# A change to a kernel

A Trainium2 kernel in raw Bass. Each change is traced through the code before it is run; then its result is given, and at the end why.

## The inputs

From the reference program:

~~~python
D_MODEL = 1024
BATCH = 1
SEQ = 256
DEPTH = 2
CHUNK = 64
HEAD_DIM = 64
ATT_HEADS = 8
ATT_KV_HEADS = 2
ATT_GROUP = ATT_HEADS // ATT_KV_HEADS
WINDOW = 128
WIN_CHUNKS = WINDOW // CHUNK
RET_HEADS = 4
RET_QK_DIM = 64
RET_V_DIM = 128
D_ATT = ATT_HEADS * HEAD_DIM
D_KV = ATT_KV_HEADS * HEAD_DIM
D_RQK = RET_HEADS * RET_QK_DIM
D_RET = RET_HEADS * RET_V_DIM
D_MIX = D_ATT + D_RET
D_IN = D_ATT + 2 * D_KV + 2 * D_RQK + 2 * D_RET
SPLIT_POINTS = [D_ATT, D_ATT + D_KV, D_ATT + 2 * D_KV, D_ATT + 2 * D_KV + D_RQK,
                D_ATT + 2 * D_KV + 2 * D_RQK, D_ATT + 2 * D_KV + 2 * D_RQK + D_RET]
N_BUCKETS = 32
MAX_DISTANCE = 128
D_FF = 2816
N_EXPERTS = 8
TOP_K = 2
N_DENSE = (DEPTH + 1) // 2
N_MOE = DEPTH // 2
EPS = 1e-6
NEG = -1e30
kernel_name = "hybrid_swa_sink_retention_moe_block"
f32 = jnp.float32
_drawn_inputs = setup_inputs
def setup_inputs(seed: int = 0) -> dict:
    key = jax.random.key(seed)
    ks = jax.random.split(key, 16)
    nrm = lambda k, shape, scale: jax.random.normal(k, shape, f32) * scale
    return {
        "x": nrm(ks[0], (BATCH, SEQ, D_MODEL), 1.0),
        "ln_mix": 1.0 + nrm(ks[1], (DEPTH, D_MODEL), 0.02),
        "w_in": nrm(ks[2], (DEPTH, D_MODEL, D_IN), D_MODEL ** -0.5),
        "w_out": nrm(ks[3], (DEPTH, D_MIX, D_MODEL), D_MIX ** -0.5),
        "rel_bias_table": nrm(ks[4], (N_BUCKETS, ATT_HEADS), 0.5),
        "sinks": nrm(ks[5], (DEPTH, ATT_HEADS), 1.0),
        "ln_ffn": 1.0 + nrm(ks[6], (DEPTH, D_MODEL), 0.02),
        "ffn_w_gate": nrm(ks[7], (N_DENSE, D_MODEL, D_FF), D_MODEL ** -0.5),
        "ffn_w_up": nrm(ks[8], (N_DENSE, D_MODEL, D_FF), D_MODEL ** -0.5),
        "ffn_w_down": nrm(ks[9], (N_DENSE, D_FF, D_MODEL), D_FF ** -0.5),
        "router_w": nrm(ks[10], (N_MOE, D_MODEL, N_EXPERTS), D_MODEL ** -0.5),
        "exp_w_gate": nrm(ks[11], (N_MOE, N_EXPERTS, D_MODEL, D_FF), D_MODEL ** -0.5),
        "exp_w_up": nrm(ks[12], (N_MOE, N_EXPERTS, D_MODEL, D_FF), D_MODEL ** -0.5),
        "exp_w_down": nrm(ks[13], (N_MOE, N_EXPERTS, D_FF, D_MODEL), D_FF ** -0.5),
        "ln_final": 1.0 + nrm(ks[14], (D_MODEL,), 0.02),
    }
def setup_inputs(seed=0):
    import zlib
    import numpy as np
    out = dict(_drawn_inputs(seed))
    spreads = {}
    factors = {'sinks': 3.158, 'ln_final': 2.878}
    for name, (base, spread) in spreads.items():
        noise = np.random.default_rng([zlib.crc32(name.encode()), seed]).standard_normal(out[name].shape)
        drawn = base * np.exp(spread * noise) if base else spread * noise
        out[name] = __import__('jax').numpy.asarray(drawn.astype(out[name].dtype))
    for name, factor in factors.items():
        out[name] = (out[name] * factor).astype(out[name].dtype)
    return out
~~~

## The kernel

This version passes the check below. Parts that the changes do not touch are left out, as marked.

~~~python
from contextlib import ExitStack
import numpy as np
import concourse.bass as bass
from concourse import mybir
F32 = mybir.dt.float32
F32R = mybir.dt.float32r
I32 = mybir.dt.int32
ALU = mybir.AluOpType
ACT = mybir.ActivationFunctionType
AX = mybir.AxisListType.X
P = 128
SEQ, D_MODEL, DEPTH = 256, 1024, 2
TT = SEQ // P
DK = D_MODEL // P
CHUNK, HEAD_DIM = 64, 64
NCH = SEQ // CHUNK
ATT_HEADS, KV_HEADS = 8, 2
PAIRS = ATT_HEADS // 2
RET_HEADS, RET_V = 4, 128
D_ATT = ATT_HEADS * HEAD_DIM
D_IN = 2304
COL_K, COL_V = 512, 640
COL_RQ, COL_RV, COL_RG = 768, 1280, 1792
N_BUCKETS, MAX_DISTANCE = 32, 128
D_FF = 2816
N_EXPERTS = 8
N_PAIRS = N_EXPERTS // 2
EPS = 1e-6
NEG = -1e30
REL = 192
UNIT = 2048
ALIGN = 128
PIECE = UNIT // 2
RING = 11
HIGHS, LOWS = 6, 3
IN_N = 256
IN_UNITS = D_IN // IN_N
OUT_UNITS = DK // 2
FC = 256
NJ = D_FF // FC
FT = D_FF // P
GU_UNITS = 2 * NJ
DOWN_UNITS = FT // 2
FFN_UNITS = GU_UNITS + DOWN_UNITS
FFN_PIECES = 2 * FFN_UNITS
GU_PIECES = 2 * GU_UNITS
MIX_UNITS = IN_UNITS + OUT_UNITS
MIX_PIECES = 2 * MIX_UNITS
FRONT_UNITS = 2 * MIX_UNITS + FFN_UNITS
FRONT_PIECES = 2 * FRONT_UNITS
IN_PIECES = 2 * IN_UNITS
E_CHUNKS = [(512 * c, 512) for c in range(5)] + [(2560, 256)]
NC = len(E_CHUNKS)
GATE_WHOLE = {7: (0, 1), 23: (2, 3), 35: (4,), 43: (5,)}
UP_WHOLE = {15: (0, 1), 31: (2, 3), 39: (4,), 43: (5,)}
TURNED = {17: 0, 18: 1, 33: 2, 34: 3, 41: 4, 45: 5}
PICK_TURN = 20
WARM = 10
PROB_TURN, RET_TURN, ATT_OUT, RET_OUT, YR_TURN = 12, 13, 14, 17, 20
RET_SCORE = {15: (0, 1), 16: (2, 3)}
EXP_CHUNKS = {7: (0, 1), 8: (2, 3)}
SPREAD_BANKS = (4, 5, 6, 7)
C_ID, C_IOTA, C_TRI, C_ONE, C_DEC = 0, 128, 256, 384, 512
C_COS = C_DEC + RET_HEADS * 256
C_SIN = C_COS + TT * 64
C_RANK = C_SIN + TT * 64
C_ALL = C_RANK + TT * N_EXPERTS
CHOSEN = 1000.0
def constants():
# ... lines 70 to 82 left out
    sign = np.tile([-1.0, 1.0], 32)
# ... lines 84 to 89 left out
def bucket_rows():
    rel = np.arange(REL) - 127
    half = N_BUCKETS // 2
    exact = half // 2
    dist = np.abs(rel)
    ratio = np.log(np.maximum(dist, 1).astype(np.float32) / np.float32(exact)).astype(np.float32)
    large = exact + (ratio / np.float32(np.log(MAX_DISTANCE / exact)) * np.float32(half - exact)).astype(np.int32)
    bucket = np.where(rel > 0, half, 0) + np.where(dist < exact, dist, np.minimum(large, half - 1))
    return (np.arange(N_BUCKETS)[:, None] == bucket[None, :]).astype(np.float32)
class Chain:
    def __init__(self, eng, sem):
        self.eng, self.sem, self.n = eng, sem, 0
    def __call__(self, ins):
        self.n += 1
        ins.then_inc(self.sem, 1)
        self.eng.wait_ge(self.sem, self.n)
    def also(self, ins):
        self.n += 1
        ins.then_inc(self.sem, 1)
def trunk(nc, x, ln_mix, w_in, w_out, rel_bias_table, sinks, ln_ffn, ffn_w_gate, ffn_w_up, ffn_w_down,
          router_w, exp_w_gate, exp_w_up, exp_w_down, ln_final, consts, buckets, out):
    with ExitStack() as ctx:
        def sb(name, shape, dt=F32):
            return ctx.enter_context(nc.sbuf_tensor(name, shape, dt))
        def sem(name):
            return ctx.enter_context(nc.semaphore(name))
# ... lines 116 to 146 left out
        x_sb = sb("x_sb", [P, TT, D_MODEL])
# ... lines 148 to 151 left out
        def at(name, offset, shape, dt=F32):
            return nc.alloc_sbuf_tensor_at(name, shape, dt, offset=base_of + offset)
# ... lines 154 to 174 left out
        hdT_hi = at("hdT_hi", 0, [P, FT, SEQ], F32R)
        hdT_lo = at("hdT_lo", 22528, [P, FT, SEQ], F32R)
# ... lines 177 to 190 left out
        psum = ctx.enter_context(nc.psum_tensor("psum", [P, 8, 512], F32))
        def bank(b):
            return psum[:, b, :]
        def turned(n, k):
            b = ((0, 1, 4, 5) if n == 2 else (0, 1, 2, 3))[k // 2]
            return psum[:, b, (k % 2) * SEQ:(k % 2 + 1) * SEQ]
        def gain_of(n, k):
            col = ((n % 2) * DEPTH + n // 2) * DK + k
            return gain_col[:, col:col + 1]
        def proj_bank(layer, u, t):
            return 4 + (2 * u + t + 2 * layer) % 4
        def gate_chunk(c):
            b, col = (c % 2, 0) if c < 5 else (1, 0)
            return psum[:, b, col:col + E_CHUNKS[c][1]]
        def up_chunk(c):
            b, col = (2 + c % 2, 0) if c < 5 else (1, 256)
            return psum[:, b, col:col + E_CHUNKS[c][1]]
        def expert_products(q):
            if q < 32:
                k, first = q % 8, 2 * (q // 8 % 2)
                return [(first + h, k, slice(512 * h, 512 * (h + 1))) for h in range(2)]
            b = 0 if q < 36 else 2 if q < 40 else 1
            return [(b, 2 * (q % 4) + h, slice(512 * h, 512 * (h + 1))) for h in range(2)]
# ... lines 214 to 218 left out
        skew = nc.dram_tensor("skew", [ATT_HEADS, 64, REL], F32, kind="Internal").ap()
# ... lines 220 to 223 left out
        piece_used = sem("piece_used")
# ... lines 225 to 228 left out
        sinks_landed, product_out = sem("sinks_landed"), sem("product_out")
# ... lines 230 to 247 left out
        x_added = sem("x_added")
# ... lines 249 to 261 left out
        for layer in range(DEPTH):
# ... lines 263 to 267 left out
        def landed_by(kind):
            return 32 if kind == "gu" else 16
# ... lines 270 to 280 left out
        def high_slot(p):
            return w_hi[:, (p - FRONT_PIECES) % HIGHS, :]
        def low_slot(p):
            return w_lo[:, (p - FRONT_PIECES) % LOWS, :]
        def raw_piece(slot, half):
            return raw[:, slot, half * PIECE:(half + 1) * PIECE]
        def high_part(act, p):
            if p >= FRONT_PIECES:
                return
            if p == 0:
                act.wait_ge(first_landed, 16)
            elif p % 2 == 0 or p == 1:
                act.wait_ge(raw_landed[(p // 2) % RING], front_landed[p // 2])
            if p >= HIGHS:
                act.wait_ge(piece_used, p - HIGHS + 1)
            nc.scalar.activation(high_slot(p), raw_piece((p // 2) % RING, p % 2), ACT.Copy).then_inc(hi_made, 1)
        def low_part(eng, p):
            if p >= FRONT_PIECES:
                return
            eng.wait_ge(hi_made, p + 1)
            if p >= LOWS:
                eng.wait_ge(piece_used, p - LOWS + 1)
            eng.tensor_tensor(low_slot(p), raw_piece((p // 2) % RING, p % 2),
                              high_slot(p).bitcast(F32), ALU.subtract).then_inc(lo_vec, 1)
        def high_part_e(act, i, q):
            if q >= FFN_PIECES:
                return
            slot = e_slot[q // 2]
            if q % 2 == 0:
                act.wait_ge(raw_landed[slot], e_total[slot] * i + (front_total[slot] + e_landed[q // 2]))
            act.wait_ge(piece_used, FFN_PIECES * i + (FRONT_PIECES + q - HIGHS + 1))
            nc.scalar.activation(w_hi[:, q % HIGHS, :], raw_piece(slot, q % 2), ACT.Copy).then_inc(hi_made, 1)
        def low_part_e(eng, i, q):
            if q >= FFN_PIECES:
                return
            eng.wait_ge(hi_made, FFN_PIECES * i + (FRONT_PIECES + q + 1))
            eng.wait_ge(piece_used, FFN_PIECES * i + (FRONT_PIECES + q - LOWS + 1))
            eng.tensor_tensor(w_lo[:, q % LOWS, :], raw_piece(e_slot[q // 2], q % 2),
                              w_hi[:, q % HIGHS, :].bitcast(F32), ALU.subtract).then_inc(lo_vec, 1)
        block = ctx.enter_context(nc.Block())
        @block.sync
        def _(sp):
            def load(kind, slot, u, gate, up, down):
                if kind == "gu":
                    j, half = u // 2, u % 2
                    dst = raw[:, slot, :].rearrange("p (k g n) -> p k g n", k=4, g=2)
                    for g, w in enumerate((gate, up)):
                        src = w[half * 4 * P:(half + 1) * 4 * P, j * FC:(j + 1) * FC]
                        sp.dma_start(dst[:, :, g, :], src.rearrange("(k p) n -> p k n", p=P)).then_inc(raw_landed[slot], 16)
                else:
                    dst = raw[:, slot, :].rearrange("p (k n) -> p k n", k=2)
                    src = down[u * 2 * P:(u + 1) * 2 * P, :]
                    sp.dma_start(dst, src.rearrange("(k p) n -> p k n", p=P)).then_inc(raw_landed[slot], 16)
            def load_x(h):
                cols = slice(512 * h, 512 * (h + 1))
                sp.dma_start(x_sb[:, :, cols], x[0, :, cols].rearrange("(t p) d -> p t d", p=P)).then_inc(x_landed[h], 16)
            load_x(0)
            sp.dma_start(gain_rows[0:2 * DK, :], ln_mix.rearrange("l (k d) -> (l k) d", d=P)).then_inc(g_landed, 16)
# ... lines 339 to 407 left out
        def _(pool):
            pool.dma_start(sink_all[:], sinks.rearrange("l h -> (l h)").partition_broadcast(P)).then_inc(sinks_landed, 16)
            def rope(layer, part):
# ... lines 411 to 416 left out
                for t in range(TT):
# ... lines 418 to 426 left out
                    pool.wait_ge(pool_links, 3 * done)
                    pool.tensor_tensor(dst, dst, tmp, ALU.add).then_inc(roped, 1)
                    pool.wait_ge(roped, done)
            first = 0
            for layer in range(DEPTH):
                for s in range(MIX_PIECES):
                    if layer == 0 and s == 3:
                        pool.dma_start(rw_sb[:], router_w[0].rearrange("(k p) e -> p k e", p=P)).then_inc(rw_landed, 16)
                    if s == 5:
                        pool.wait_ge(skew_written, 16)
                        pool.wait_ge(piece_used, first + 1)
                        pool.memset(score[:, 0, :, 0:64], NEG).then_inc(pad_ready, 1)
                    if s == 7:
# ... lines 440 to 450 left out
            pool.wait_ge(gain_landed, 32)
            pool.wait_ge(x_added, n * (4 * N_EXPERTS) + 10)
            pool.tensor_tensor(xg[:, 0, :], x_sb[:, 0, :], gain_last, ALU.mult).then_inc(xg_made, 1)
        @block.scalar
        def _(act):
            high = lambda p: high_part(act, p)
            act.dma_start(cst[:, 0:P], consts[:, 0:P]).then_inc(i_landed, 16)
            act.dma_start(gain_rows[2 * DK:4 * DK, :], ln_ffn.rearrange("l (k d) -> (l k) d", d=P)).then_inc(g_landed, 16)
            act.dma_start(bucket_sb[:], buckets).then_inc(t_landed, 16)
            def norm_squares(n):
                if n == 0:
                    for h in range(2):
                        act.wait_ge(x_landed[h], 16)
                elif n < 4:
                    act.wait_ge(x_added, 4 * n)
                for t in range(TT):
                    nc.scalar.activation(squares[:, t, :], x_sb[:, t, :], ACT.Square,
                                         accum_out=ssum[:, t:t + 1]).then_inc(squared, 1)
            def norm_root(n):
                act.wait_ge(var_made, n + 1)
                nc.scalar.activation(rstd[:, 1, :], rstd[:, 0, :], ACT.Sqrt).then_inc(root_made, 1)
            def turned_high(n, tiles=range(DK)):
                for k in tiles:
                    if k % 2 == 0:
                        act.wait_ge(h_turned, 4 * n + k // 2 + 1)
                    nc.scalar.activation(aT_hi[:, k, :], turned(n, k), ACT.Copy, scale=gain_of(n, k)).then_inc(h_hi, 1)
            act.wait_ge(gain_turned, 1)
            nc.scalar.activation(gain_col[:], psum[:, 7, 2 * REL:2 * REL + 4 * DK], ACT.Copy).then_inc(gain_ready, 1)
            act.wait_ge(gain_ready, 1)
            first = 0
            for layer in range(DEPTH):
                n = 2 * layer
                turned_high(n, range(4))
                if layer == 0:
                    high(0)
                else:
                    high(first - 2 + HIGHS)
                    high(first - 1 + HIGHS)
                turned_high(n, range(4, DK))
                if layer == 0:
                    high(1)
                norm_squares(n)
                if layer == 0:
                    high(2)
                norm_root(n)
                if layer == 0:
                    act.wait_ge(rows_done, 1)
                    for b in range(2):
                        nc.scalar.activation(bias_rows[:, 2 * b:2 * b + 2, :], psum[:, 6 + b, 0:2 * REL].rearrange("p (k r) -> p k r", k=2),
                                             ACT.Copy).then_inc(rows_out, 1)
                    for p in range(3, HIGHS):
                        high(p)
                for s in range(MIX_PIECES):
                    if s < IN_PIECES and s % 2 == 1:
                        u = s // 2
                        act.wait_ge(rstd_made, n + 1)
                        act.wait_ge(piece_used, first + 2 * u + 2)
                        if u == COL_K // IN_N:
                            keys = psum[:, proj_bank(layer, u, 0), 0:128].rearrange("p (h d) -> p h d", h=KV_HEADS)
# ... lines 510 to 535 left out
                    if s == 17:
                        act.wait_ge(piece_used, first + IN_PIECES)
                        act.wait_ge(att_done, layer + 1)
                        for t in range(TT):
                            nc.scalar.activation(aT_hi[:, 0:4, t * P:(t + 1) * P], bank(t).rearrange("p (k t) -> p k t", k=4),
                                                 ACT.Copy).then_inc(ya_hi, 1)
                    if s < MIX_PIECES - 2:
                        high(first + s + HIGHS)
                    if s == RET_OUT:
                        for t in range(TT):
# ... lines 546 to 554 left out
                        nc.scalar.activation(rroot[:], rvar[:], ACT.Sqrt).then_inc(rroot_made, 1)
                    if s == YR_TURN:
                        act.wait_ge(yr_turned, layer + 1)
                        for t in range(TT):
                            nc.scalar.activation(aT_hi[:, 4:8, t * P:(t + 1) * P], bank(t).rearrange("p (k t) -> p k t", k=4),
                                                 ACT.Copy).then_inc(yr_hi, 1)
                first += MIX_PIECES
                if layer == 1:
                    break
                n = 2 * layer + 1
                turned_high(n, range(4))
                high(first - 2 + HIGHS)
                high(first - 1 + HIGHS)
                turned_high(n, range(4, DK))
                norm_squares(n)
                norm_root(n)
                def dense_high(j):
                    act.wait_ge(hid_turned, j + 1)
                    nc.scalar.activation(hdT_hi[:, 2 * j:2 * j + 2, :], bank(4 + j % 2).rearrange("p (k t) -> p k t", k=2),
                                         ACT.Copy).then_inc(hidT_hi, 1)
                for s in range(FFN_PIECES):
                    j = s // 4
                    if s < GU_PIECES and s % 4 == 3:
                        act.wait_ge(rstd_made, n + 1)
                        for t in range(TT):
                            act.wait_ge(piece_used, first + 4 * j + 4)
                            if j >= 1:
                                act.wait_ge(hid_turned, j)
# ... lines 583 to 586 left out
                    if s < FFN_PIECES - 2:
                        high(first + s + HIGHS)
                first += FFN_PIECES
            for k in (0, 1, 4, 5):
# ... lines 591 to 599 left out
            def gather_high(v, b):
                act.wait_ge(gathered, 4 * v + (b + 1))
                nc.scalar.activation(aT_hi[:, 2 * b:2 * b + 2, :], bank(b).rearrange("p (k t) -> p k t", k=2), ACT.Copy).then_inc(g_hi, 1)
            act.wait_ge(route_ready, 1)
            n_pass = act.value_load(passes_i[0:1, 0:1], min_val=1, max_val=2)
            def output_high(o):
                act.wait_ge(piece_used, FFN_PIECES * o + (FRONT_PIECES + FFN_PIECES))
                for b in range(2):
                    nc.scalar.activation(oe_hi[:, 512 * b:512 * (b + 1)], bank(6 + b), ACT.Copy).then_inc(oe_hi_made, 1)
            def act_expert(r, e):
                i, v, j = N_EXPERTS * r + e, N_PAIRS * r + e // 2, e % 2
                for q in range(HIGHS):
                    if e == 0 and q == 2:
                        for b in range(4):
# ... lines 614 to 619 left out
                for q in range(FFN_PIECES):
                    for c in GATE_WHOLE.get(q, ()):
                        act.wait_ge(piece_used, FFN_PIECES * i + (FRONT_PIECES + q + 1))
                        if c == 0:
                            act.wait_ge(rstd_e_made, v + 1)
# ... lines 625 to 636 left out
                    if j == 1 and e < N_EXPERTS - 1 and q in (57, 59):
                        gather_high(v + 1, (q - 57) // 2)
                    high_part_e(act, i, q + HIGHS)
            with act.Fori(0, n_pass) as r:
                nc.scalar.activation(table_first[:], ssum[:, 0:1], ACT.Silu)
# ... lines 642 to 645 left out
            for t in range(TT):
                act.wait_ge(x_added, n_pass * (4 * N_EXPERTS) + (12 + 2 * (t - 1)))
                nc.scalar.activation(squares[:, t, :], x_sb[:, t, :], ACT.Square, accum_out=ssum[:, t:t + 1]).then_inc(squared, 1)
                act.wait_ge(var_made, 5 + t)
                nc.scalar.activation(rstd[:, 1, t:t + 1], rstd[:, 0, t:t + 1], ACT.Sqrt).then_inc(root_made, 1)
# ... lines 651 to 654 left out
        def _(dve):
            link = Chain(dve, vec_links)
            low = lambda p: low_part(dve, p)
            def factor(var, root, scratch, fac):
                link(dve.reciprocal(fac, root))
                link(dve.tensor_tensor(scratch, fac, fac, ALU.mult))
                link(dve.tensor_tensor(scratch, scratch, var, ALU.mult))
                link(dve.tensor_scalar(scratch, scratch, -0.5, 1.5, ALU.mult, ALU.add))
                return dve.tensor_tensor(fac, fac, scratch, ALU.mult)
            def norm_var(n):
                dve.wait_ge(squared, TT * (n + 1))
                dve.tensor_scalar(rstd[:, 0, :], ssum[:], 1.0 / D_MODEL, EPS, ALU.mult, ALU.add).then_inc(var_made, 1)
            def norm_factor(n):
                dve.wait_ge(root_made, n + 1)
                factor(rstd[:, 0, :], rstd[:, 1, :], newton[:, 0, 0:2], rstd[:, 2, :]).then_inc(rstd_made, 1)
                dve.wait_ge(rstd_made, n + 1)
            def turned_low(n, tiles=range(DK)):
                for k in tiles:
                    dve.wait_ge(h_hi, DK * n + (k | 1) + 1)
                    dve.scalar_tensor_tensor(out=aT_lo[:, k, :], in0=turned(n, k), scalar=gain_of(n, k), in1=aT_hi[:, k, :].bitcast(F32),
                                             op0=ALU.mult, op1=ALU.subtract).then_inc(h_lo, 1)
            def add_to_x(n, banks, last):
                for half in range(2):
                    for t in range(TT):
                        if 2 * half + t < 3:
                            dve.wait_ge(product_out, 3 * n + 2 * half + t + 1)
                        else:
                            dve.wait_ge(piece_used, last + 1)
                        xs = x_sb[:, t, 512 * half:512 * (half + 1)]
                        dve.tensor_tensor(xs, bank(banks[2 * t + half]), xs, ALU.add).then_inc(x_added, 1)
            dve.wait_ge(t_landed, 32)
            dve.tensor_copy(table_rows[:], table_sb[:].unsqueeze(2).to_broadcast([N_BUCKETS, ATT_HEADS, 64])).then_inc(rows_ready, 1)
            dve.wait_ge(gain_ready, 1)
            first = 0
            for layer in range(DEPTH):
                n = 2 * layer
                turned_low(n, range(4))
                if layer == 0:
                    low(0)
                else:
                    low(first - 2 + LOWS)
                    low(first - 1 + LOWS)
                turned_low(n, range(4, DK))
                if layer == 0:
                    low(1)
                norm_var(n)
                if layer == 0:
                    low(2)
                norm_factor(n)
                if layer == 0:
                    dve.wait_ge(sinks_landed, 16)
                    for h in range(2):
                        rows = slice(64 * h, 64 * h + 64)
                        src = sink_all[rows, :].rearrange("p (l k h) -> p l k h", l=DEPTH, h=2)[:, :, :, h]
                        link(dve.tensor_copy(sinkc[rows, :, :], src))
                    link(dve.tensor_scalar(nsinkc[:], sinkc[:], -1.0, None, ALU.mult))
                for s in range(MIX_PIECES):
                    if s < IN_PIECES and s % 2 == 1:
                        u = s // 2
                        dve.wait_ge(rstd_made, n + 1)
                        dve.wait_ge(piece_used, first + 2 * u + 2)
                        if u == COL_K // IN_N:
                            keys = psum[:, proj_bank(layer, u, 1), 0:128].rearrange("p (h d) -> p h d", h=KV_HEADS)
# ... lines 718 to 728 left out
                    if s == 7:
                        dve.wait_ge(bias_landed, 32)
                        dve.wait_ge(pad_ready, layer + 1)
                        for c in range(NCH):
                            lo = 64 if c == 0 else 0
                            dve.wait_ge(scored, NCH * layer + c + 1)
                            link(dve.scalar_tensor_tensor(
                                out=score[:, c, :, lo:128], in0=bank(c).rearrange("p (k s) -> p k s", k=PAIRS)[:, :, lo:128],
                                scalar=HEAD_DIM ** -0.5, in1=bias[:, :, lo:128], op0=ALU.mult, op1=ALU.add))
                            cols = slice(c * PAIRS, (c + 1) * PAIRS)
                            link(dve.tensor_reduce(smax[:, cols], score[:, c, :, :], AX, ALU.max))
# ... lines 740 to 743 left out
                        dve.tensor_tensor(esink[:].rearrange("p (c k) -> p c k", c=NCH), sink,
                                          nmax[:].rearrange("p (c k) -> p c k", c=NCH), ALU.add).then_inc(esink_ready, 1)
                    if s == 9:
                        dve.wait_ge(exp_done, 17 * (layer + 1))
# ... lines 748 to 773 left out
                    if s < MIX_PIECES - 2:
                        low(first + s + LOWS)
                    if s == 17:
                        for t in range(TT):
                            dve.wait_ge(r_squared, TT * layer + t + 1)
                            link(dve.tensor_reduce(rsum[:, 4 * t:4 * t + 4], o_sq[:, t, :].rearrange("p (h e) -> p h e", e=RET_V), AX, ALU.add))
                        dve.tensor_scalar(rvar[:], rsum[:], 1.0 / RET_V, EPS, ALU.mult, ALU.add).then_inc(rvar_made, 1)
                        dve.wait_ge(swished, TT * (layer + 1))
                        for t in range(TT):
# ... lines 783 to 786 left out
                        link(factor(rvar[:], rroot[:], newton[:, 1, :], rfac[:]))
                        for t in range(TT):
                            g = proj[:, t, COL_RG:COL_RG + 512].rearrange("p (h e) -> p h e", e=RET_V)
                            r = rfac[:, 4 * t:4 * t + 4].unsqueeze(2).to_broadcast([P, RET_HEADS, RET_V])
                            dve.tensor_tensor(g, g, r, ALU.mult).then_inc(yr_made, 1)
                    if s == YR_TURN:
                        for t in range(TT):
                            dve.wait_ge(yr_hi, TT * layer + t + 1)
                            yr = slice(t * P, (t + 1) * P)
                            dve.tensor_tensor(aT_lo[:, 4:8, yr], bank(t).rearrange("p (k t) -> p k t", k=4),
                                              aT_hi[:, 4:8, yr].bitcast(F32), ALU.subtract).then_inc(yr_lo, 1)
                first += MIX_PIECES
                add_to_x(2 * layer, (4, 5, 6, 7), first - 1)
                if layer == 1:
                    break
                turned_low(2 * layer + 1, range(4))
                low(first - 2 + LOWS)
                low(first - 1 + LOWS)
                turned_low(2 * layer + 1, range(4, DK))
                n = 1
                norm_var(n)
                norm_factor(n)
                for s in range(FFN_PIECES):
                    j = s // 4
                    if s < GU_PIECES and s % 4 == 3:
                        for t in range(TT):
                            dve.wait_ge(gate_made, 2 * j + t + 1)
                            dve.scalar_tensor_tensor(out=hid_d[:, t, :], in0=psum[:, (2 * j + t) % 4, FC:2 * FC], scalar=rstd[:, 2, t:t + 1],
                                                     in1=hid_d[:, t, :], op0=ALU.mult, op1=ALU.mult).then_inc(hid_made, 1)
                    if s % 4 == 1 and 1 <= j <= NJ:
                        dve.wait_ge(hidT_hi, j)
                        cols = slice(2 * (j - 1), 2 * j)
                        dve.tensor_tensor(hdT_lo[:, cols, :], bank(4 + (j - 1) % 2).rearrange("p (k t) -> p k t", k=2),
                                          hdT_hi[:, cols, :].bitcast(F32), ALU.subtract).then_inc(hidT_lo, 1)
                    if s < FFN_PIECES - 2:
                        low(first + s + LOWS)
                first += FFN_PIECES
                add_to_x(1, (6, 7, 2, 3), first - 1)
            for k in (2, 3, 6, 7):
                dve.wait_ge(h_turned, 12 + k // 2 + 1)
                dve.tensor_scalar(rT[:, k, :], turned(3, k), gain_of(3, k), None, ALU.mult).then_inc(rT_vec, 1)
            dve.wait_ge(gain_landed, 16)
            dve.wait_ge(x_added, 12)
            for t in range(TT):
                dve.tensor_tensor(xg[:, t, :], x_sb[:, t, :], gain[:], ALU.mult).then_inc(xg_made, 1)
            link.also(dve.memset(mask3[:, 2 * N_EXPERTS:], 0.0))
            norm_var(3)
            dve.wait_ge(logits_done, 1)
            lg = psum[:, 4, 0:TT * N_EXPERTS].rearrange("p (t e) -> p t e", t=TT)
            order = cst[:, C_RANK:C_RANK + TT * N_EXPERTS].rearrange("p (t e) -> p t e", t=TT)
# ... lines 837 to 839 left out
            def wide(c):
                return c.unsqueeze(2).to_broadcast([P, TT, N_EXPERTS])
            def first_largest(values, top, hot):
                link(dve.tensor_reduce(top, values, AX, ALU.max))
                for t in range(TT):
                    step = link if t == TT - 1 else link.also
                    step(dve.scalar_tensor_tensor(out=tmp[:, t, :], in0=values[:, t, :], scalar=top[:, t:t + 1], in1=order[:, t, :],
                                                  op0=ALU.is_equal, op1=ALU.mult))
                link(dve.tensor_reduce(col, tmp, AX, ALU.max))
                link(dve.tensor_tensor(hot, tmp, wide(col), ALU.is_equal))
            first_largest(lg, top1, hot1)
            link(dve.scalar_tensor_tensor(out=rest, in0=hot1, scalar=-3e38, in1=lg, op0=ALU.mult, op1=ALU.add))
            first_largest(rest, top2, hot2)
            dve.tensor_tensor(mask, hot1, hot2, ALU.add).then_inc(mask_made, 1)
            link.also(dve.tensor_tensor(diff, top2, top1, ALU.subtract))
            norm_factor(3)
# ... lines 856 to 859 left out
            link.also(dve.tensor_reduce(passes_f[:], psum[:, 5, 16:24], AX, ALU.max))
            link(dve.scalar_tensor_tensor(out=posx[:, :, 0:8], in0=mask, scalar=CHOSEN, in1=rank, op0=ALU.mult, op1=ALU.add))
            def mark_slots(i):
                for t in range(TT):
                    for j in range(2):
                        slot = posx[:, t, i + j:i + j + 1] if isinstance(i, int) else posx[:, t, bass.ds(i + j, 1)]
                        dve.tensor_scalar(pick[:, t, j * P:(j + 1) * P], iota, slot, None, ALU.is_equal).then_inc(picked, 1)
            def gather_low(v, b):
                dve.wait_ge(g_hi, 4 * v + (b + 1))
                dve.tensor_tensor(aT_lo[:, 2 * b:2 * b + 2, :], bank(b).rearrange("p (k t) -> p k t", k=2),
                                  aT_hi[:, 2 * b:2 * b + 2, :].bitcast(F32), ALU.subtract).then_inc(g_lo, 1)
            def rstd_low(v):
                dve.wait_ge(rstd_gathered, v + 1)
                dve.tensor_copy(rstd_e[:], psum[:, 5, 300:302]).then_inc(rstd_e_made, 1)
            def output_low(o):
                for b in range(2):
                    dve.wait_ge(oe_hi_made, 2 * o + (b + 1))
                    cols = slice(512 * b, 512 * (b + 1))
                    dve.tensor_tensor(oe_lo[:, cols], bank(6 + b), oe_hi[:, cols].bitcast(F32), ALU.subtract).then_inc(oe_lo_made, 1)
            def add_output(o):
                dve.wait_ge(x_added, 4 * o + 12)
                for t in range(TT):
                    for half in range(2):
                        dve.wait_ge(spread, 4 * o + (2 * t + half + 1))
                        xs = x_sb[:, t, 512 * half:512 * (half + 1)]
                        dve.scalar_tensor_tensor(out=xs, in0=bank(SPREAD_BANKS[2 * t + half]), scalar=gatex[:, t, bass.ds(o, 1)], in1=xs,
                                                 op0=ALU.mult, op1=ALU.add).then_inc(x_added, 1)
            mark_slots(0)
            link(dve.tensor_scalar(passes_f[:], passes_f[:], float(P), 1.0, ALU.is_gt, ALU.add))
# ... lines 889 to 904 left out
            def vec_expert(r, e):
# ... lines 906 to 915 left out
                for q in range(FFN_PIECES):
                    if e > 0 and q == 3:
                        add_output(i - 1)
                    for c in UP_WHOLE.get(q, ()):
                        dve.wait_ge(piece_used, FFN_PIECES * i + (FRONT_PIECES + q + 1))
                        dve.wait_ge(e_gate, NC * i + (c + 1))
                        part = hid_e[:, c % 2, 0:E_CHUNKS[c][1]]
# ... lines 923 to 939 left out
            with dve.Fori(0, n_pass) as r:
# ... lines 941 to 948 left out
                add_output(N_EXPERTS * r + N_EXPERTS - 1)
            dve.wait_ge(x_added, n_pass * (4 * N_EXPERTS) + 12)
            dve.wait_ge(gain_landed, 32)
            for t in range(TT):
                one = slice(t, t + 1)
                dve.wait_ge(squared, 4 * TT + t + 1)
                dve.tensor_scalar(rstd[:, 0, one], ssum[:, one], 1.0 / D_MODEL, EPS, ALU.mult, ALU.add).then_inc(var_made, 1)
                dve.wait_ge(root_made, 5 + t)
                factor(rstd[:, 0, one], rstd[:, 1, one], newton[:, 0, one], rstd[:, 2, one]).then_inc(rstd_made, 1)
# ... lines 958 to 963 left out
        def _(pe):
            def turn(dst, src):
                return pe.matmul(dst, src, ident, is_transpose=True, start=True, stop=True, skip_group_check=True)
            def mm(dst, a, b, start, stop):
                return pe.matmul(dst, a, b, start=start, stop=stop, skip_group_check=True)
            def turn_h(n, halves=range(2)):
                for half in halves:
                    if n == 0:
                        pe.wait_ge(x_landed[half], 16)
                    for t in range(TT):
                        if n > 0:
                            pe.wait_ge(x_added, 4 * (n - 1) + 2 * half + t + 1)
                        for k in range(4 * half, 4 * half + 4):
                            ins = turn(turned(n, k)[:, t * P:(t + 1) * P], x_sb[:, t, k * P:(k + 1) * P])
                            if t == 1 and k % 2 == 1:
                                ins.then_inc(h_turned, 1)
                    if n == 0 and half == 0:
                        pe.wait_ge(g_landed, 32)
                        pe.matmul(psum[:, 7, 2 * REL:2 * REL + 4 * DK], gain_rows[:], ident[0:4 * DK, 0:4 * DK], is_transpose=True,
                                  start=True, stop=True, skip_group_check=True).then_inc(gain_turned, 1)
            def piece(p, products, i=None, tiles=None):
                r = p if i is not None else p - FRONT_PIECES
                high, low = w_hi[:, r % HIGHS, :], w_lo[:, r % LOWS, :]
                if i is None:
                    pe.wait_ge(hi_made, p + 1)
                else:
                    pe.wait_ge(hi_made, FFN_PIECES * i + (FRONT_PIECES + p + 1))
                for n, (dst, hi, lo, cols, start, stop) in enumerate(products):
                    if tiles:
                        pe.wait_ge(h_hi, tiles[n])
                        pe.wait_ge(h_lo, tiles[n])
                    mm(dst, hi, high[:, cols], start, False)
                    mm(dst, lo, high[:, cols], False, False)
                if i is None:
                    pe.wait_ge(lo_vec, p + 1)
                else:
                    pe.wait_ge(lo_vec, FFN_PIECES * i + (FRONT_PIECES + p + 1))
                for n, (dst, hi, lo, cols, start, stop) in enumerate(products):
                    ins = mm(dst, hi, low[:, cols], False, stop)
                ins.then_inc(piece_used, 1)
            def last_two(p, n, hi, lo, banks, ks):
                def products(low, half):
                    for j in range(2):
                        part = (w_lo[:, (p + j - FRONT_PIECES) % LOWS, :] if low else w_hi[:, (p + j - FRONT_PIECES) % HIGHS, :])
                        if half == 0:
                            pe.wait_ge(lo_vec if low else hi_made, p + j + 1)
                        for t in range(TT):
                            toks = slice(t * P, (t + 1) * P)
                            cols = slice(512 * half, 512 * (half + 1))
                            dst = bank(banks[2 * t + half])
                            ins = mm(dst, hi[:, ks[j], toks], part[:, cols], False, low and j == 1)
                            if not low:
                                ins = mm(dst, lo[:, ks[j], toks], part[:, cols], False, False)
                            elif j == 1 and 2 * half + t < 3:
                                ins.then_inc(product_out, 1)
                        if low and half == 1:
                            ins.then_inc(piece_used, 1)
                products(False, 0)
                products(True, 0)
                products(False, 1)
                turn_h(n, (0,))
                products(True, 1)
                turn_h(n, (1,))
            pe.wait_ge(i_landed, 16)
            first = 0
            turn_h(0)
            for layer in range(DEPTH):
                for s in range(MIX_PIECES - 1):
                    if s < IN_PIECES:
                        u, half = s // 2, s % 2
                        if s == 2 and layer == 0:
                            pe.wait_ge(rows_out, 2)
                        if half == 0 and u >= 2:
                            pe.wait_ge(proj_act, IN_UNITS * layer + u - 1)
                            pe.wait_ge(proj_vec, IN_UNITS * layer + u - 1)
                        prods, tiles = [], []
                        for k in range(4):
                            for t in range(TT):
                                kk = 4 * half + k
                                toks = slice(t * P, (t + 1) * P)
                                tiles.append(2 * DK * layer + kk + 1)
                                prods.append((psum[:, proj_bank(layer, u, t), 0:IN_N], aT_hi[:, kk, toks], aT_lo[:, kk, toks],
                                              slice(k * IN_N, (k + 1) * IN_N), kk == 0, kk == DK - 1))
                        piece(first + s, prods, tiles=tiles if u == 0 else None)
                    else:
                        k = s - IN_PIECES
                        if k == 0:
                            pe.wait_ge(ya_hi, TT * (layer + 1))
                            pe.wait_ge(ya_lo, TT * (layer + 1))
                            pe.wait_ge(proj_act, IN_UNITS * (layer + 1))
                            pe.wait_ge(proj_vec, IN_UNITS * (layer + 1))
                        if k == 4:
                            pe.wait_ge(yr_hi, TT * (layer + 1))
                            pe.wait_ge(yr_lo, TT * (layer + 1))
                        if k == DK - 2:
                            last_two(first + s, 2 * layer + 1, aT_hi, aT_lo, (4, 5, 6, 7), (DK - 2, DK - 1))
                            continue
                        prods = []
                        for half in range(2):
                            for t in range(TT):
                                toks = slice(t * P, (t + 1) * P)
                                prods.append((bank(4 + 2 * t + half), aT_hi[:, k, toks], aT_lo[:, k, toks],
                                              slice(512 * half, 512 * (half + 1)), k == 0, k == DK - 1))
                        piece(first + s, prods)
                    if layer == 0 and s == 0:
                        pe.wait_ge(rows_ready, 1)
# ... lines 1070 to 1141 left out
                                ins = mm(dst, s_ret[:, h, t * P:(t + 1) * P], proj[:, 0, v], True, t == 0)
                                if t == 1:
                                    ins = mm(dst, s_ret[:, h, 256:384], proj[:, 1, v], False, True)
                            ins.then_inc(r_out, 1)
                    if s == YR_TURN:
                        pe.wait_ge(yr_made, TT * (layer + 1))
                        for t in range(TT):
                            for k in range(4):
                                ins = turn(psum[:, t, k * P:(k + 1) * P], proj[:, t, COL_RG + k * P:COL_RG + (k + 1) * P])
                        ins.then_inc(yr_turned, 1)
                first += MIX_PIECES
                if layer == 1:
                    break
                for s in range(FFN_PIECES - 1):
                    j = s // 4
                    if s < GU_PIECES:
                        if s % 4 == 0 and j >= 2:
                            pe.wait_ge(hid_made, 2 * (j - 1))
                        prods, tiles = [], []
                        for t in range(TT):
                            for k in range(2):
                                kk = 2 * (s % 4) + k
                                toks = slice(t * P, (t + 1) * P)
                                tiles.append(DK + max(kk + 1, 2 * t + 2))
                                prods.append((bank((2 * j + t) % 4), aT_hi[:, kk, toks], aT_lo[:, kk, toks],
                                              slice(512 * k, 512 * (k + 1)), kk == 0, kk == DK - 1))
                        if s == 4:
                            pe.wait_ge(h_lo, 2 * DK)
                        piece(first + s, prods, tiles=tiles if j == 0 else None)
                    else:
                        ft = s - GU_PIECES
                        if ft == 0:
                            pe.wait_ge(hid_made, 2 * (NJ - 1))
                        if ft % 2 == 0:
                            pe.wait_ge(hidT_hi, ft // 2 + 1)
                            pe.wait_ge(hidT_lo, ft // 2 + 1)
                        if ft == FT - 2:
                            last_two(first + s, 2, hdT_hi, hdT_lo, (6, 7, 2, 3), (FT - 2, FT - 1))
                            continue
                        prods = []
                        for half in range(2):
                            for t in range(TT):
                                toks = slice(t * P, (t + 1) * P)
                                prods.append((bank((6, 7, 2, 3)[2 * t + half]), hdT_hi[:, ft, toks], hdT_lo[:, ft, toks],
                                              slice(512 * half, 512 * (half + 1)), ft == 0, ft == FT - 1))
                        piece(first + s, prods)
                    if s % 4 == 1 and 1 <= j <= NJ:
                        pe.wait_ge(hid_made, 2 * j)
                        if j >= 3:
                            pe.wait_ge(hidT_hi, j - 2)
                            pe.wait_ge(hidT_lo, j - 2)
                        for k in range(2):
                            for t in range(TT):
                                col = k * SEQ + t * P
                                ins = turn(psum[:, 4 + (j - 1) % 2, col:col + P], hid_d[:, t, k * P:(k + 1) * P])
                        ins.then_inc(hid_turned, 1)
# ... lines 1198 to 1230 left out
            def spread_out(o, v):
                pe.wait_ge(rstd_e_made, v + 1)
                for t in range(TT):
                    for half in range(2):
                        if t == 0:
                            pe.wait_ge(oe_hi_made, 2 * o + (half + 1))
                            pe.wait_ge(oe_lo_made, 2 * o + (half + 1))
                        cols = slice(512 * half, 512 * (half + 1))
                        b = SPREAD_BANKS[2 * t + half]
                        mm(bank(b), put[:, t * P:(t + 1) * P], oe_hi[:, cols], True, False)
                        mm(bank(b), put[:, t * P:(t + 1) * P], oe_lo[:, cols], False, True).then_inc(spread, 1)
# ... lines 1242 to 1246 left out
            def tensor_expert(r, e):
                i, v, j = N_EXPERTS * r + e, N_PAIRS * r + e // 2, e % 2
                mine = slice(j * P, (j + 1) * P)
                for q in range(FFN_PIECES):
# ... lines 1251 to 1261 left out
                    else:
# ... lines 1263 to 1265 left out
                        if ft % 4 == 0:
                            pe.wait_ge(e_hi, NC * i + (ft // 4 + 1))
                            pe.wait_ge(e_lo, NC * i + (ft // 4 + 1))
                        prods = []
                        for half in range(2):
# ... lines 1271 to 1275 left out
                    if q in TURNED:
                        c = TURNED[q]
                        pe.wait_ge(e_hid, NC * i + (c + 1))
                        if c == 0:
                            pe.wait_ge(x_added, 4 * i + 12)
                        if c >= 2:
                            pe.wait_ge(e_hi, NC * i + (c - 1))
# ... lines 1283 to 1294 left out
            with pe.Fori(0, n_pass) as r:
                with pe.If(r > 0):
                    pe.wait_ge(x_added, (4 * N_EXPERTS) * r + 12)
                    gather(4 * N_PAIRS * r + 4)
                with pe.Else():
# ... lines 1300 to 1303 left out
_INS = ["x", "ln_mix", "w_in", "w_out", "rel_bias_table", "sinks", "ln_ffn", "ffn_w_gate", "ffn_w_up", "ffn_w_down",
        "router_w", "exp_w_gate", "exp_w_up", "exp_w_down", "ln_final"]
def kernel(**inputs):
    import concourse.bacc as bacc
    from concourse.bass_utils import run_bass_kernel_spmd
    nc = bacc.Bacc("TRN2", target_bir_lowering=False, num_devices=1)
    arrays = {f"in_{name}": np.ascontiguousarray(inputs[name]) for name in _INS}
    arrays["const_tables"] = constants()
    arrays["const_buckets"] = bucket_rows()
    args = [nc.dram_tensor(name, a.shape, mybir.dt.from_np(a.dtype), kind="ExternalInput").ap() for name, a in arrays.items()]
    out = nc.dram_tensor("out", (1, SEQ, D_MODEL), F32, kind="ExternalOutput").ap()
    trunk(nc, *args, out)
    r = run_bass_kernel_spmd(nc, [arrays], core_ids=[0])
    return r.results[0]["out"]
~~~

## The check

Each version is built for the chip and then run in the instruction-level simulator with its race detector on. The run must end, and the outputs must be finite and agree with the reference within bounds. A version can fail by a data race, a semaphore race, a deadlock, NaN or inf, wrong values, a read of memory that it has not written, or a refusal by the build. The simulator fills memory that was never written with NaN and refuses most reads of bytes that still belong to an earlier tile.

## Change 1, to the kernel above

~~~diff
--- before.py
+++ after.py
@@ -485,10 +485,11 @@
                     high(0)
                 else:
                     high(first - 2 + HIGHS)
-                    high(first - 1 + HIGHS)
                 turned_high(n, range(4, DK))
                 if layer == 0:
                     high(1)
+                else:
+                    high(first - 1 + HIGHS)
                 norm_squares(n)
                 if layer == 0:
                     high(2)
@@ -564,8 +565,8 @@
                 n = 2 * layer + 1
                 turned_high(n, range(4))
                 high(first - 2 + HIGHS)
+                turned_high(n, range(4, DK))
                 high(first - 1 + HIGHS)
-                turned_high(n, range(4, DK))
                 norm_squares(n)
                 norm_root(n)
                 def dense_high(j):
@@ -673,15 +674,14 @@
                     dve.wait_ge(h_hi, DK * n + (k | 1) + 1)
                     dve.scalar_tensor_tensor(out=aT_lo[:, k, :], in0=turned(n, k), scalar=gain_of(n, k), in1=aT_hi[:, k, :].bitcast(F32),
                                              op0=ALU.mult, op1=ALU.subtract).then_inc(h_lo, 1)
-            def add_to_x(n, banks, last):
-                for half in range(2):
-                    for t in range(TT):
-                        if 2 * half + t < 3:
-                            dve.wait_ge(product_out, 3 * n + 2 * half + t + 1)
-                        else:
-                            dve.wait_ge(piece_used, last + 1)
-                        xs = x_sb[:, t, 512 * half:512 * (half + 1)]
-                        dve.tensor_tensor(xs, bank(banks[2 * t + half]), xs, ALU.add).then_inc(x_added, 1)
+            def add_to_x(n, banks, last, half):
+                for t in range(TT):
+                    if 2 * half + t < 3:
+                        dve.wait_ge(product_out, 3 * n + 2 * half + t + 1)
+                    else:
+                        dve.wait_ge(piece_used, last + 1)
+                    xs = x_sb[:, t, 512 * half:512 * (half + 1)]
+                    dve.tensor_tensor(xs, bank(banks[2 * t + half]), xs, ALU.add).then_inc(x_added, 1)
             dve.wait_ge(t_landed, 32)
             dve.tensor_copy(table_rows[:], table_sb[:].unsqueeze(2).to_broadcast([N_BUCKETS, ATT_HEADS, 64])).then_inc(rows_ready, 1)
             dve.wait_ge(gain_ready, 1)
@@ -692,11 +692,13 @@
                 if layer == 0:
                     low(0)
                 else:
+                    add_to_x(1, (6, 2, 7, 3), first - 1, 1)
                     low(first - 2 + LOWS)
-                    low(first - 1 + LOWS)
                 turned_low(n, range(4, DK))
                 if layer == 0:
                     low(1)
+                else:
+                    low(first - 1 + LOWS)
                 norm_var(n)
                 if layer == 0:
                     low(2)
@@ -796,13 +798,15 @@
                             dve.tensor_tensor(aT_lo[:, 4:8, yr], bank(t).rearrange("p (k t) -> p k t", k=4),
                                               aT_hi[:, 4:8, yr].bitcast(F32), ALU.subtract).then_inc(yr_lo, 1)
                 first += MIX_PIECES
-                add_to_x(2 * layer, (4, 5, 6, 7), first - 1)
+                add_to_x(2 * layer, (4, 5, 6, 7), first - 1, 0)
                 if layer == 1:
+                    add_to_x(2, (4, 5, 6, 7), first - 1, 1)
                     break
-                turned_low(2 * layer + 1, range(4))
+                turned_low(1, range(4))
+                add_to_x(0, (4, 5, 6, 7), first - 1, 1)
                 low(first - 2 + LOWS)
+                turned_low(1, range(4, DK))
                 low(first - 1 + LOWS)
-                turned_low(2 * layer + 1, range(4, DK))
                 n = 1
                 norm_var(n)
                 norm_factor(n)
@@ -821,7 +825,7 @@
                     if s < FFN_PIECES - 2:
                         low(first + s + LOWS)
                 first += FFN_PIECES
-                add_to_x(1, (6, 7, 2, 3), first - 1)
+                add_to_x(1, (6, 2, 7, 3), first - 1, 0)
             for k in (2, 3, 6, 7):
                 dve.wait_ge(h_turned, 12 + k // 2 + 1)
                 dve.tensor_scalar(rT[:, k, :], turned(3, k), gain_of(3, k), None, ALU.mult).then_inc(rT_vec, 1)
@@ -1023,10 +1027,9 @@
                 products(False, 1)
                 turn_h(n, (0,))
                 products(True, 1)
-                turn_h(n, (1,))
             pe.wait_ge(i_landed, 16)
             first = 0
-            turn_h(0)
+            turn_h(0, (0,))
             for layer in range(DEPTH):
                 for s in range(MIX_PIECES - 1):
                     if s < IN_PIECES:
@@ -1045,6 +1048,8 @@
                                 prods.append((psum[:, proj_bank(layer, u, t), 0:IN_N], aT_hi[:, kk, toks], aT_lo[:, kk, toks],
                                               slice(k * IN_N, (k + 1) * IN_N), kk == 0, kk == DK - 1))
                         piece(first + s, prods, tiles=tiles if u == 0 else None)
+                        if s == 0:
+                            turn_h(2 * layer, (1,))
                     else:
                         k = s - IN_PIECES
                         if k == 0:
@@ -1151,6 +1156,7 @@
                         ins.then_inc(yr_turned, 1)
                 first += MIX_PIECES
                 if layer == 1:
+                    turn_h(3, (1,))
                     break
                 for s in range(FFN_PIECES - 1):
                     j = s // 4
@@ -1168,6 +1174,8 @@
                         if s == 4:
                             pe.wait_ge(h_lo, 2 * DK)
                         piece(first + s, prods, tiles=tiles if j == 0 else None)
+                        if s == 0:
+                            turn_h(1, (1,))
                     else:
                         ft = s - GU_PIECES
                         if ft == 0:
@@ -1176,13 +1184,13 @@
                             pe.wait_ge(hidT_hi, ft // 2 + 1)
                             pe.wait_ge(hidT_lo, ft // 2 + 1)
                         if ft == FT - 2:
-                            last_two(first + s, 2, hdT_hi, hdT_lo, (6, 7, 2, 3), (FT - 2, FT - 1))
+                            last_two(first + s, 2, hdT_hi, hdT_lo, (6, 2, 7, 3), (FT - 2, FT - 1))
                             continue
                         prods = []
                         for half in range(2):
                             for t in range(TT):
                                 toks = slice(t * P, (t + 1) * P)
-                                prods.append((bank((6, 7, 2, 3)[2 * t + half]), hdT_hi[:, ft, toks], hdT_lo[:, ft, toks],
+                                prods.append((bank((6, 2, 7, 3)[2 * t + half]), hdT_hi[:, ft, toks], hdT_lo[:, ft, toks],
                                               slice(512 * half, 512 * (half + 1)), ft == 0, ft == FT - 1))
                         piece(first + s, prods)
                     if s % 4 == 1 and 1 <= j <= NJ:
~~~

### Trace

1. The hunks in order.
 - ACT, layer start: `high(first - 1 + HIGHS)` moves behind `turned_high(n, range(4, DK))` (`hi_made`, `w_hi`).
 - ACT, before the dense FFN: the same move.
 - DVE: `add_to_x` takes one `half` per call (`product_out`, `piece_used`, `x_added`).
 - DVE, layer 1 start: the half-1 add for n=1 comes after `turned_low(2, range(4))`; the lows are split around the second `turned_low`.
 - DVE, mix end: half 0, then `turned_low(1, range(4))`, then half 1; layer 1 adds both halves in a row.
 - DVE, FFN end: half 0 only, banks (6, 2, 7, 3).
 - PE: `last_two` drops `turn_h(n, (1,))`; the opening call is `turn_h(0, (0,))`.
 - PE: `turn_h(2 * layer, (1,))` after mix piece 0, `turn_h(3, (1,))` before the break, `turn_h(1, (1,))` after FFN piece 0.
 - PE: the down product's banks become (6, 2, 7, 3).

2. Is every half 1 turned exactly once? n=0 and n=2 come from `turn_h(2 * layer, (1,))`, n=1 from FFN s=0, n=3 from the break. Half 0 comes from the opening call and from `last_two` with n=1, 2, 3. Each half gives two `h_turned` (k odd, t=1), so `4 * n + k // 2 + 1` keeps its meaning: for n=2, half 0 reaches 10 and half 1 reaches 12.

3. Opening, n=0. PE turns half 0 into banks 0 and 1, then turns the gains into bank 7, since that block stands under `n == 0 and half == 0`. ACT copies the gains, makes tiles 0..3, then `high(0)`; DVE makes low tiles 0..3, then `low(0)`. Piece 0 asks `h_hi`/`h_lo` 1..4, `hi_made` 1 and `lo_vec` 1. None of these depends on half 1. PE then waits `x_landed[1]`, turns into banks 2 and 3, and ACT goes on at k=4. Piece 0 writes banks 4 and 5. Piece 1 needs `high(1)`/`low(1)`, which come after tiles 4..7, by then turned. The rows product follows in PE order, and ACT reaches `rows_done` later. No cycle is visible.

4. Mix to FFN, n=1, first=26 (18 + 8 pieces). `last_two` puts half 0 in banks 4 and 6, half 1 in 5 and 7. DVE waits `product_out` 1 and 2 and adds, giving `x_added` 1 and 2. PE's `turn_h(1, (0,))` asks just these, then PE issues `products(True, 1)`. DVE's half-1 add comes after `turned_low(1, range(4))`, waiting `product_out` 3 and `piece_used` 26; both come from `products(True, 1)`, which waits on no new tile. Then `x_added` is 3 and 4, which `turn_h(1, (1,))` asks.

5. Does FFN piece 0 block before that turn? It needs `hi_made` 27 and `lo_vec` 27. Piece 26's high was made at mix s=20, its low at mix s=23 (`first + s + LOWS` = 26), within `s < 24`. It therefore does not need `low(27)`, which now follows the half-1 add. Piece 1 does: `low(27)` waits `piece_used` 25, already given by `last_two`. Piece 2 needs `low(28)`, after tiles 4..7, which need only piece 0 and its turn. ACT's `high(30)` and `high(31)` wait 25 and 26. No cycle.

6. Does FFN piece 0 overwrite turned tiles that are still being read? It writes banks 0 (t=0) and 1 (t=1). The tile list gives `DK + max(kk + 1, 2 * t + 2)`: 10, 10 for t=0, 12, 12 for t=1, on `h_hi` and on `h_lo`. Bank 0 carried k=0, 1 and bank 1 k=2, 3, so both readers are through. Half 1 then goes to banks 2 and 3 while DVE may have read 5 and 7: different banks. j=1 first writes 2 and 3 at s=4, behind `h_lo` 16. Bank 4 is next written at s=5 behind `hid_made` 2, which DVE issues after its adds. This closes.

7. FFN to layer 1, n=2. `banks[2 * t + half]` over (6, 2, 7, 3) gives half 0 in 6 and 7, half 1 in 2 and 3, identically in the two PE places and the DVE calls. The down product starts after `hid_made` 20, which releases j=9's banks 2 and 3; j=10 uses 0 and 1. Bank 0 and 1 are free for half 0 of n=2, since s=45 waited `hid_made` 22.

8. Layer 1's piece 0 writes `proj_bank(1, 0, t)` = 6 and 7 while half 1 is still unadded. This is where the old order (6, 7, 2, 3) would have collided, as it held half 1 in 7 and 3. Under the new one 6 and 7 held half 0, and `turn_h(2, (0,))` waited `x_added` 5 and 6, so DVE has read both. DVE then reads 2 and 3 behind `product_out` 6 and `piece_used` first; PE is away from them. Bank 2 is read while PE may write 3, which is no conflict: the Trainium skill sets collisions by bank and quadrant.

9. Half 1 of n=2 goes to banks 4 and 5. Their last contents, turned hidden tiles, were read under `hidT_hi`/`hidT_lo` 11 at ft=20. Layer 1's u=1 writes `4 + (2 + t + 2) % 4` = 4 and 5 at s=2 with no projection wait of its own; but s=1 waits tiles `16 + kk + 1` up to 24 on both semaphores, so the readers of 4 and 5 are finished.

10. Are `aT_hi`/`aT_lo` tiles 6 and 7 rewritten under `last_two`? ACT writes tiles 4..7 only after `h_turned` of half 1, which comes after `products(True, 1)` in PE order; the Trainium skill says matmuls start and complete in program order. Tiles 0..3 were last read by pieces before `last_two`. Losing the earlier `piece_used` wait of the second `high` therefore costs nothing.

11. `x_sb`: `norm_squares(n)` waits `x_added` 4n, reached by the half-1 add before `norm_var(n)`; DVE does not wait on squares before that add. At n=1 and n=2 ACT has passed tiles 4..7 by then. The next write of half 1 is behind many PE pieces after its turn. All `x_added` increments remain DVE's, and those of `add_to_x` go half 0 before half 1, four per n.

12. End, n=3: DVE adds half 0 (9, 10) and half 1 (11, 12) consecutively; PE does half 0 inside `last_two`, then `products(True, 1)`, then `turn_h(3, (1,))` at the break, into banks 2 and 3. The order equals the previous one; `x_added` 12 and `h_turned` 16 hold for the router reads.

13. Omitted lines (load waits on the sync queue, score products) are not seen; layer 1's score work comes after s=1's tile waits, and DVE's half-1 add precedes those tiles. The riskiest new access is layer 1's piece 0 writing banks 6 and 7 beside the delayed half-1 add; the bank order (6, 2, 7, 3) with `pe.wait_ge(x_added, 4 * (n - 1) + 2 * half + t + 1)` closes it. No fault was found, so the forecast is a pass.

Verdict before the run: it passes the check (chance of passing: 90 in 100).

### Result

The version passed the check.

## Why change 1 passed

A near version failed with a data race:

~~~text
PsumBankConflict: PSUM bank conflict (core 0): DVE READ(psum) and the earlier PE WRITE(psum) both use PSUM bank 7, partitions 0-31, and nothing orders them: the earlier instruction is PE instruction #1541 and engine DVE is only synchronized with PE instructions through #1536.
Prior Instruction I-10889 :  PE Matmult out=[dt.float32@psum_set+3584:[[4096, 128], [1, 256]]] in=[dt.float32r@w_hi_set+4096:[[6144, 128], [1, 256]], dt.float32r@aT_lo_set+128:[[2048, 128], [1, 128]]] start_tensor_calc=False stop_tensor_calc=False tile_size=(128, 128) tile_position=(0, 0) 
[cut]
~~~

From that version to this one:

~~~diff
--- before.py
+++ after.py
@@ -693,5 +693,5 @@
                     low(0)
                 else:
-                    add_to_x(1, (6, 7, 2, 3), first - 1, 1)
+                    add_to_x(1, (6, 2, 7, 3), first - 1, 1)
                     low(first - 2 + LOWS)
                 turned_low(n, range(4, DK))
@@ -826,5 +826,5 @@
                         low(first + s + LOWS)
                 first += FFN_PIECES
-                add_to_x(1, (6, 7, 2, 3), first - 1, 0)
+                add_to_x(1, (6, 2, 7, 3), first - 1, 0)
             for k in (2, 3, 6, 7):
                 dve.wait_ge(h_turned, 12 + k // 2 + 1)
@@ -1185,5 +1185,5 @@
                             pe.wait_ge(hidT_lo, ft // 2 + 1)
                         if ft == FT - 2:
-                            last_two(first + s, 2, hdT_hi, hdT_lo, (6, 7, 2, 3), (FT - 2, FT - 1))
+                            last_two(first + s, 2, hdT_hi, hdT_lo, (6, 2, 7, 3), (FT - 2, FT - 1))
                             continue
                         prods = []
@@ -1191,5 +1191,5 @@
                             for t in range(TT):
                                 toks = slice(t * P, (t + 1) * P)
-                                prods.append((bank((6, 7, 2, 3)[2 * t + half]), hdT_hi[:, ft, toks], hdT_lo[:, ft, toks],
+                                prods.append((bank((6, 2, 7, 3)[2 * t + half]), hdT_hi[:, ft, toks], hdT_lo[:, ft, toks],
                                               slice(512 * half, 512 * (half + 1)), ft == 0, ft == FT - 1))
                         piece(first + s, prods)
~~~

The riskiest place is the start of layer 1. PE issues mix piece 0 before DVE has added half 1 of the FFN product to `x_sb`. That piece writes `proj_bank(1, 0, t)`, banks 6 and 7. With (6, 2, 7, 3), `banks[2 * t + half]` puts half 0 in 6 and 7 and half 1 in 2 and 3. Before the piece, `turn_h(2, (0,))` waits `x_added` 5 and 6, so DVE has finished with 6 and 7.

The near version kept (6, 7, 2, 3) in the two adds and the two PE places, so half 1 lay in 7 and 3. The message's write starts at 3584 = 7 * 512 and is 256 wide. It reads `aT_lo` from 128 and `w_hi` from 4096, slot 4, where piece 92 sits: (92 - 118) % 6 = 4. That is layer 1's piece 0, k=0, t=1. The DVE read is likely the half-1, t=0 add, ordered only by `product_out` 6. Five matmuls lie from that increment to this write, which fits #1536 and #1541.

The deciding rule comes from the message: a DVE read and a PE write of one bank must be ordered. The Trainium skill's PSUM page says the same per bank and quadrant.

On a chip. No chip run of this version is shown, and a pass in the simulator leaves that open.

The trace in hindsight. The forecast was right. Step 8 decided it: it found layer 1's piece 0 in banks 6 and 7 beside the delayed half-1 add, and said the old order "held half 1 in 7 and 3". The near version's message shows that collision in bank 7. Step 7's bank split and step 9's waits recount correctly: half 0 in 6 and 7, half 1 in 2 and 3, tile waits up to 24 before banks 4 and 5 are reused.



Step 13 rested on left-out lines for the score products and the sync queue's loads; the pass settles both in the simulator, as it does the deadlock doubts of steps 3 and 5.

To carry over. When an add that drains PSUM banks is delayed past the next phase's first matmuls, list the banks of the delayed half and those the matmuls write. Where both touch the same quadrant, they must be disjoint, or a wait must order them.
